# A change to a kernel

A Trainium2 kernel in Tile. Each change is traced through the code before it is run; then its result is given, and at the end why.

## The inputs

From the reference program:

~~~python
D_MODEL = 1024
BATCH = 1
SEQ = 1024
DEPTH = 1
DEC_BATCH = 1
DEC_SEQ = 32
PAST_LEN = 1024
CHUNK = 64
D_ATT = D_MODEL // 2
D_SSM = D_MODEL // 2
D_MIX = D_ATT + D_SSM
N_HEADS = D_ATT // 64
HEAD_DIM = 64
SSM_GROUP = 16
N_SSM_GROUPS = D_SSM // SSM_GROUP
STATE_DIM = 64
Q_BLOCK = 128
EPS = 1e-6
D_IN = 4 * D_ATT + 2 * D_SSM
kernel_name = 'hymba_s5_stickbreaking_stream_step'
~~~

The reference program's inputs, by name, type and shape:

~~~text
x_prompt: float32 [1, 1024, 1024]
x_sample: float32 [1, 32, 1024]
cache_k: float32 [1, 1, 1024, 8, 64]
cache_v: float32 [1, 1, 1024, 8, 64]
state_ssm_re: float32 [1, 1, 32, 64]
state_ssm_im: float32 [1, 1, 32, 64]
ln_g: float32 [1, 1024]
w_in: float32 [1, 1024, 3072]
ssm_a_re: float32 [1, 32, 64]
ssm_a_im: float32 [1, 32, 64]
ssm_log_dt: float32 [1, 32]
ssm_b_re: float32 [1, 32, 64, 16]
ssm_b_im: float32 [1, 32, 64, 16]
ssm_c_re: float32 [1, 32, 16, 64]
ssm_c_im: float32 [1, 32, 16, 64]
ssm_d: float32 [1, 512]
w_glu: float32 [1, 512, 512]
b_glu: float32 [1, 512]
g_att: float32 [1, 512]
g_ssm: float32 [1, 512]
w_out: float32 [1, 1024, 1024]
final_g: float32 [1024]
~~~

## The kernel

This version passes the check below. Parts that the changes do not touch are left out, as marked.

~~~python
import math
from contextlib import ExitStack
import concourse.bass as bass
import concourse.tile as tile
from concourse import mybir
from concourse._compat import with_exitstack
F32 = mybir.dt.float32
F32R = mybir.dt.float32r
BF = mybir.dt.bfloat16
I32 = mybir.dt.int32
AF = mybir.ActivationFunctionType
OP = mybir.AluOpType
D = 1024
TP = 1024
TS = 32
T = TP + TS
H = 8
KT = D // 128
EPS = 1e-6
TC = [(0, 256), (256, 384), (640, 416)]
NM = 416
NCH = 133
NB = 134
NK = 25
RSS = 47
RSW = 60
LEAD = 1
WARM = 9
SQP = ()
SQD = 0
WL = {1: ((1, slice(0, 1)),), 2: ((0, slice(1, 3)), (1, slice(1, 3))), 4: ((0, slice(3, 8)),), 5: ((1, slice(3, 8)),)}
PREP = [("w", 1, slice(0, 1)), ("x", 1), ("w", 0, slice(1, 3)), ("w", 1, slice(1, 3)), ("x", 2), ("p", 3), ("s", 0), ("x", 3), ("w", 0, slice(3, 5)), ("p", 3), ("x", 4), ("w", 1, slice(3, 5)), ("s", 1), ("p", 4), ("x", 5), ("w", 0, slice(5, 8)), ("s", 2), ("p", 5), ("x", 6), ("w", 1, slice(5, 8)), ("x", 7), ("l", 4), ("l", 5), ("p", 60), ("s", 3), ("s", 4), ("s", 5), ("s", 6), ("s", 7)]
PST = 44
TMB = 2
WDVE = 8
OY = 2000.0
OZ = 3000.0
PUT = 1
WAIT = {'md': (0, 0, 4, 2), 'Tm': (10, 14, 7, 8), 'ud': (1, 1, 2, 5), 'ul': (2, 1, 1, 1), 'yd': (1, 2, 2, 2), 'yj': (5, 0, 2, 3), 'W': (5, 2, 1, 1), 'U': (8, 6, 3, 10), 'b': (2, 1, 1, 1), 'S': (1, 1, 1, 1), 'V': (1, 1, 1, 1), 'glu': (11, 11, 10), 'T': (1, 1, 1, 1), 'y': (17, 10, 16, 14), 'gate': (10, 10, 10, 11)}
MAGIC = 12582912.0
TURN = 6.2831845
NEG = -1e30
CW = 1057
RATIO = (2.15, 1.2, 1.35, 1.05, 1.6, 0.7, 1.55, 0.95)
LAG = 2
GPW = (128, 256, 384, 512, 640, 896, 1024)
ST = 2
DY = 1800.0
WY = 500.0
WSTEP = {(1, 1): 0, (2, 1): 256, (2, 5): 512}
DEC = [(2, 1, 3), (3, 0, 1)]
EARLY = (0,)
ORDER = [f"{n}{m}" for n in "us" for m in range(4)] + [f"g{p}" for p in EARLY] + ["q0", "k0", "v0"]
# ... lines 54 to 59 left out
def hymba_step(ctx, tc, xT, xn, w_in, ln_g, kcT, vc, w_glu, b_glu, w_out, g_att, g_ssm, final_g,
# ... lines 61 to 63 left out
    const = ctx.enter_context(tc.tile_pool(name="const", bufs=1))
    big = ctx.enter_context(tc.tile_pool(name="big", bufs=1))
    wst = ctx.enter_context(tc.tile_pool(name="wst", bufs=2))
    dram = ctx.enter_context(tc.tile_pool(name="dram", bufs=1, space=bass.MemoryType.DRAM))
    psum = ctx.enter_context(tc.tile_pool(name="psum", bufs=1, space=bass.MemoryType.PSUM))
    ctx.enter_context(tc.manual_schedule())
    def pt(tag, n):
        return psum.tile([128, 512], F32, name=tag, tag=tag, bufs=n)
    def p_pj():
        return pt("pj", 2)
    def p_z():
        return pt("z", 2)
    def p_tr():
        return pt("tr", 2)
    def p_pv():
        return pt("pv", 2)
    def act(out, in_, f=AF.Copy, **kw):
        nc.scalar.activation(out, in_, f, **kw)
    def tt(out, a, b, op, eng=None):
        (eng or nc.vector).tensor_tensor(out, a, b, op)
    def ts(out, a, s1, s2, o1, o2=None, eng=None):
        if o2 is None:
            (eng or nc.vector).tensor_scalar(out, a, s1, None, o1)
        else:
            (eng or nc.vector).tensor_scalar(out, a, s1, s2, o1, o2)
    lng = const.tile([128, KT], F32, name="lng")
    xh = big.tile([128, KT, T], F32R, name="xh")
    xl = big.tile([128, KT, T], F32R, name="xl")
    raw_t, hi_t, lo_t = {}, {}, {}
    NWC = 24
    def w_load(ci):
        r = wst.tile([128, KT // 2, 128], F32, name="w_raw")
        nc.scalar.dma_start(r, w_in[ci // 2][:, KT // 2 * (ci % 2):KT // 2 * (ci % 2 + 1)])
        raw_t[ci] = r
    def w_split(ci, eng=None):
        if ci % 2 == 0:
            hi_t[ci // 2] = wst.tile([128, KT, 128], F32R, name="w_hi")
            lo_t[ci // 2] = wst.tile([128, KT, 128], F32R, name="w_lo")
        c = slice(KT // 2 * (ci % 2), KT // 2 * (ci % 2 + 1))
        h, l = hi_t[ci // 2][:, c], lo_t[ci // 2][:, c]
        act(h, raw_t[ci])
        tt(l, raw_t.pop(ci), h, OP.subtract, eng or nc.gpsimd)
    U0, GS0 = 0, 4
    V, QK, GA = [[ORDER.index(f"{a}{p}") for p in range(4)] for a in ("v", "q", "g")]
    ident = const.tile([128, 128], F32, name="ident")
    identb = const.tile([128, 128], BF, name="identb")
    maskb = const.tile([128, 160], BF, name="maskb")
    ones = const.tile([128, 1], F32, name="ones")
    nc.vector.memset(ones, 1.0)
    mhalf = const.tile([128, 1], F32, name="mhalf")
    nc.vector.memset(mhalf, -0.5)
    gatt = const.tile([128, 4], F32, name="gatt")
    gssm = const.tile([128, 4], F32, name="gssm")
    bglu = const.tile([128, 4], F32, name="bglu")
    rsA = const.tile([128, 9], F32, name="rsA")
    rsS = const.tile([128, 9], F32, name="rsS")
    Q = {}
    def open_pair0():
        p0 = ctx.enter_context(tc.tile_pool(name="p0", bufs=1))
        Q["A"] = p0.tile([128, TP], F32R, name="qA")
        Q["K"] = p0.tile([128, TP], F32R, name="kA")
        qB[0] = p0.tile([128, TP], F32R, name="qB0")
        kB[0] = p0.tile([128, TP], F32R, name="kB0")
        Q["KL"] = p0.tile([128, TP], F32R, name="kLA")
        kL[0] = p0.tile([128, TP], F32R, name="kL0")
        nc.gpsimd.memset(Q["KL"][64:128].bitcast(F32), 0.0)
        nc.gpsimd.memset(kL[0][0:64].bitcast(F32), 0.0)
        vS[0] = p0.tile([128, 8, 256], F32R, name="vS0")
        for nm in ("BDh", "BDl"):
            Q[nm] = p0.tile([128, 4, 128], F32R, name=nm)
            nc.gpsimd.memset(Q[nm].bitcast(F32), 0.0)
        Q["KSh"] = p0.tile([128, 4, TS], F32R, name="KSh")
        Q["KSl"] = p0.tile([128, 4, TS], F32R, name="KSl")
        Q["p"] = p0
    qB, kB, kL, vS = {}, {}, {}, {}
    kvst = ctx.enter_context(tc.tile_pool(name="kvst", bufs=2))
    ssm_d = dram.tile([128, 4, T], F32, name="ssm_d")
    att_d = dram.tile([128, 4, T], F32, name="att_d")
    gs_d = dram.tile([128, 4, T], F32, name="gs_d")
    tga_d = dram.tile([128, 4, T], F32, name="tga_d")
    yp_d = dram.tile([T, D], F32, name="yp_d")
    vs_d = dram.tile([TS, 4, 128], F32, name="vs_d")
    def rsqrt(out, src, inv_n, t1, t2):
        g = nc.gpsimd
        ts(t1, src, inv_n, EPS, OP.mult, OP.add, g)
        tt(out, t1, mhalf[:t1.shape[0]].to_broadcast(list(t1.shape)), OP.pow, g)
        tt(t2, out, out, OP.mult, g)
        tt(t2, t2, t1, OP.mult, g)
        ts(t2, t2, -0.5, 1.5, OP.mult, OP.add, g)
        tt(out, out, t2, OP.mult, g)
    def sums(rs, sq):
        pp = p_tr()
        s_, a_, b_ = rsc, rst[:, 0], rst[:, 1]
        nc.vector.memset(s_, 1.0)
        for b in range(9):
            n = min(128, T - 128 * b)
            nc.tensor.matmul(pp[:n, b:b + 1], sq[:, 128 * b:128 * b + n], ones,
                             start=True, stop=True)
        nc.vector.tensor_copy(s_[:, 0:8], pp[:, 0:8])
        nc.vector.tensor_copy(s_[0:TS, 8:9], pp[0:TS, 8:9])
        rsqrt(rs, s_, 1.0 / 512, a_, b_)
    s2 = ExitStack()
    ss = s2.enter_context(tc.tile_pool(name="ss", bufs=1))
    pin = ss.tile([128, 3, 16], F32, name="pin")
    mds = [dram.tile([256, 128], F32, name=f"md{i}") for i in range(2)]
    zz = ss.tile([128, 128], F32, name="zz", tag="WT")
    nc.vector.memset(zz, 0.0)
    xTr = xT.rearrange("(k p) t -> p k t", p=128)
    rsx = const.tile([128, T], F32, name="rsx")
    xin = tc.tile_pool(name="xin", bufs=1, side="right")
    xp = xin.__enter__()
    def x_split(k, c=slice(0, T)):
        act(xh[:, k, c], xr[k][:, c], scale=lng[:, k:k + 1])
        nc.vector.scalar_tensor_tensor(xl[:, k, c], xr[k][:, c], lng[:, k:k + 1], xh[:, k, c], OP.mult, OP.subtract)
    def x_sq(k):
        act(xr[k], xr[k], AF.Square)
        if 0 < k < 4:
            tt(xr[0], xr[0], xr[k], OP.add, nc.gpsimd)
        elif k > 4:
            tt(xr[4], xr[4], xr[k], OP.add)
        if k == 7:
            tt(xr[0], xr[0], xr[4], OP.add)
    rsc = const.tile([128, 9], F32, name="rsc")
    rst = const.tile([128, 2, 9], F32, name="rst")
    def x_rs():
# ... lines 189 to 197 left out
        for i, (t0, n) in enumerate(TC):
# ... lines 199 to 203 left out
            act(rsx[:, t0:t0 + n], pb[:, :n])
            done.add(f"rs{i}")
            yield 3 if i == 0 else 1
    def blk(b):
        return min(128, T - 128 * b), slice(128 * b, min(T, 128 * b + 128))
    w01 = [ss.tile([128, KT, 128], F32, name="w01", tag="U", bufs=2) for _ in range(2)]
    def w01_load(c, k, eng=None):
        (eng or nc.sync).dma_start(w01[c][:, k], w_in[c][:, k])
    def w01_split(c, k):
        act(hi_t[c][:, k], w01[c][:, k])
        tt(lo_t[c][:, k], w01[c][:, k], hi_t[c][:, k], OP.subtract)
    P = ss.tile([128, 24, 16], F32, name="P")
    PW = ss.tile([128, 2, 16, 9], F32, name="PW")
    n_p = [0]
    def pv():
        n_p[0] += 1
        return P[:, n_p[0] - 1]
    def stt(out, a, sc, b_, o1, o2):
        nc.vector.scalar_tensor_tensor(out, a, sc, b_, o1, o2)
    def exp_(out, x, t1, t2):
# ... lines 224 to 240 left out
        ki = ss.tile([128, 16], I32, name="ki")
# ... lines 242 to 246 left out
    are, aim, ldt = pin[:, 0], pin[:, 1], pin[:, 2]
    dt, mag, ang, fr, fi, w1, w2, w3, phi, den, x1, x2, sn, cs_, ar1 = [pv() for _ in range(15)]
    def params_a():
        nc.gpsimd.memset(PW[:, 0, :, 0:1], 1.0)
        nc.gpsimd.memset(PW[:, 1, :, 0:1], 0.0)
        yield from exp_(dt, ldt, w1, w2)
        tt(ang, aim, dt, OP.mult)
        yield
# ... lines 255 to 269 left out
        yield
        yield from exp_(mag, w3, w1, w2)
        for src in (mag, m8, m8):
            tt(m8, src, src, OP.mult)
# ... lines 274 to 285 left out
    def some(n):
        for _ in range(n):
            next(pa, None)
    xr = [xp.tile([128, T], F32, name=f"xr{k}") for k in range(KT)]
    for c in range(2):
        hi_t[c] = wst.tile([128, KT, 128], F32R, name="w_hi")
        lo_t[c] = wst.tile([128, KT, 128], F32R, name="w_lo")
# ... lines 293 to 308 left out
    cst = ss.tile([128, 160], F32, name="cst", tag="V", bufs=2)
# ... lines 310 to 321 left out
    for o in PREP:
# ... lines 323 to 330 left out
        else:
            w_load(o[1])
    tasks, done = [], set()
    now = [0]
    def spawn(g):
        tasks.append([0, g])
    def tick():
        now[0] += 1
        for t in list(tasks):
            w = t[0]
            if (w not in done) if isinstance(w, str) else (w > now[0]):
                continue
            try:
                w = next(t[1])
            except StopIteration:
                tasks.remove(t)
                continue
            t[0] = w if isinstance(w, str) else now[0] + w
    def p_c():
        n_b[0] += 1
        return p_pv() if n_b[0] % 3 == 2 else p_pj()
    def after(f, m):
        if m >= 0:
            yield f"{f}{m}"
    n_b = [0]
    later = []
    def run_later():
        for f in list(later):
            f[0] -= 1
            if f[0] <= 0:
                later.remove(f)
                f[1]()
# ... lines 363 to 406 left out
    def put(dst, src):
        later.append([PUT, lambda: nc.sync.dma_start(dst, src)])
    def scaled(i, t0, n, ps, st):
        o = st.tile([128, NM], F32, name="kv_out")
        tt(o[:, :n], ps[:, :n], rsx[:, t0:t0 + n], OP.mult)
        return o
    def flush():
        while later:
            run_later()
# ... lines 416 to 449 left out
    def split_v(p, st):
        def evac(i, t0, n, ps):
            vo = scaled(i, t0, n, ps, st)
            put(vT_out[p * 128:(p + 1) * 128, t0:t0 + n], vo[:, :n])
            def fin():
# ... lines 455 to 463 left out
                if m < n:
                    e = pp[0:TS, nb * 128:(nb + 1) * 128]
                    vn = st.tile([128, NM], F32, name="kv_out")
# ... lines 467 to 470 left out
    def silu(i, t0, n, ps, st, dst):
        zo = scaled(i, t0, n, ps, st)
        sg = st.tile([128, NM], F32, name="kv_out")
        act(sg[:, :n], zo[:, :n], AF.Sigmoid)
        tt(sg[:, :n], sg[:, :n], zo[:, :n], OP.mult)
        put(dst[:, t0:t0 + n], sg[:, :n])
    def ga_evac(p, st):
        def evac(i, t0, n, ps):
            silu(i, t0, n, ps, st, tga_d[:, p])
        return evac
    def stack_v(dst, src):
        for hh in range(2):
            act(dst[:, :, 192 * hh:192 * hh + 64], src[:, :, 64 * hh:64 * hh + 64])
        for hh in range(2):
            tt(dst[:, :, 64 + 64 * hh:128 + 64 * hh], src[:, :, 64 * hh:64 * hh + 64],
               dst[:, :, 192 * hh:192 * hh + 64], OP.subtract)
    def drain(g):
        for _ in g:
            pass
    with ExitStack() as s1:
        Y1 = {}
        def open_y1():
            nc.vector.tensor_copy(identb, ident)
            nc.vector.tensor_copy(maskb, cst)
            xin.__exit__(None, None, None)
            y1 = s1.enter_context(tc.tile_pool(name="y1", bufs=1, side="right"))
            Y1["y"] = y1.tile([128, 4, T], F32, name="y_nat")
            Y1["p"] = y1
            done.add("open")
        h0t = ss.tile([128, 2, 16], F32, name="h0t")
        nc.sync.dma_start(h0t, h0)
        bm = ss.tile([128, 2, 16, 16], F32, name="bm", tag="Y")
        nc.sync.dma_start(bm, bmat)
        dst = ss.tile([128, 32], F32, name="dst")
        nc.sync.dma_start(dst, dsk)
        kidx = ss.tile([128, NK], F32, name="kidx")
        nc.sync.dma_start(kidx, consts_in[:, 288:288 + NK])
        gp = nc.gpsimd
        hpi = ss.tile([128, 1], F32, name="hpi")
        nc.vector.memset(hpi, math.pi / 2)
        def sincos(s_out, c_out, u, t1):
            act(s_out, u, AF.Sin, scale=TURN)
            stt(t1, u, -1.0, u, OP.mult, OP.min)
            act(c_out, t1, AF.Sin, scale=TURN, bias=hpi)
        def cms(ore, oim, ar, ai, br, bi, t, eng=None, conj=False):
            for o, a, b, c, d, f in ((ore, ar, br, ai, bi, conj), (oim, ar, bi, ai, br, not conj)):
                tt(o, a, b, OP.mult, eng)
                yield
                tt(t, c, d, OP.mult, eng)
                yield
                tt(o, o, t, OP.add if f else OP.subtract, eng)
                yield
        def cm(*a):
            for _ in cms(*a):
                pass
        def cmw(out, a, s, b, t):
            n = out.shape[1] // 2
            tt(t, s, b[:, n:3 * n], OP.mult)
            yield
            tt(out, a, b[:, 0:2 * n], OP.mult)
            yield
            tt(out, out, t, OP.add)
            yield
        def cmr(out, a, b, t, conj=False):
            r = [a[:, i:i + 1].to_broadcast(list(b.shape)) for i in range(2)]
            tt(t, r[1], b[:, ::-1], OP.mult)
            yield
            tt(out, r[0], b, OP.mult)
            yield
            for i in range(2):
                tt(out[:, i], out[:, i], t[:, i], OP.add if conj == (i == 0) else OP.subtract)
                yield
        bb = ss.tile([128, 2, 16, 16], F32, name="bb")
        fin = ss.tile([128, 4, 16], F32, name="fin")
        def params_b():
            tt(x1, are, are, OP.mult)
            tt(x2, aim, aim, OP.mult)
            tt(den, x1, x2, OP.add)
            nc.vector.reciprocal(den, den)
            sincos(sn, cs_, phi, x1)
            tt(PW[:, 0, :, 1], mag, cs_, OP.mult)
            tt(PW[:, 1, :, 1], mag, sn, OP.mult)
        def params_c():
            t9 = ss.tile([128, 16, 8], F32, name="t9", tag="Ms")
            for s in (1, 2, 4):
                br = PW[:, 0, :, s:s + 1].to_broadcast([128, 16, s])
                bi = PW[:, 1, :, s:s + 1].to_broadcast([128, 16, s])
                cm(PW[:, 0, :, s + 1:2 * s + 1], PW[:, 1, :, s + 1:2 * s + 1],
                   PW[:, 0, :, 1:s + 1], PW[:, 1, :, 1:s + 1], br, bi, t9[:, :, :s])
        def params_d():
            yield "pb"
            ai1 = PW[:, 1, :, 1]
            ts(ar1, PW[:, 0, :, 1], -1.0, None, OP.add)
            tt(x1, ar1, are, OP.mult)
            tt(x2, ai1, aim, OP.mult)
            tt(sn, ai1, are, OP.mult)
            tt(cs_, ar1, aim, OP.mult)
            tt(x1, x1, x2, OP.add)
            tt(x2, sn, cs_, OP.subtract)
            tt(fr, x1, den, OP.mult)
            tt(fi, x2, den, OP.mult)
            tb = ss.tile([128, 16, 16], F32, name="tb", tag="tW")
            frb = fr[:, :, None].to_broadcast([128, 16, 16])
            fib = fi[:, :, None].to_broadcast([128, 16, 16])
            for _ in cms(bb[:, 0], bb[:, 1], bm[:, 0], bm[:, 1], frb, fib, tb):
                yield 1
            done.add("pd")
        M = {m: {} for m in range(4)}
        RT = ss.tile([128, 2, 16, NK], F32, name="RT")
        def angles():
            u = ss.tile([128, 16, NK], F32, name="ang_u", tag="E")
            v = ss.tile([128, 16, NK], F32, name="ang_v", tag="W")
            sb = [128, 16, NK]
            kb = kidx[:, None, :].to_broadcast(sb)
            yield "pa"
            tt(v, kb, p8[:, :, None].to_broadcast(sb), OP.mult)
            yield 1
            ts(v, v, MAGIC, MAGIC, OP.add, OP.subtract)
            yield 1
            tt(u, kb, ph[:, :, None].to_broadcast(sb), OP.mult)
            yield 1
            tt(u, u, v, OP.subtract)
            yield 1
            tt(v, kb, pl[:, :, None].to_broadcast(sb), OP.mult)
            yield 1
            tt(u, u, v, OP.add)
            yield 1
            ts(u, u, 0.5, -0.5, OP.min, OP.max)
            yield 1
            sincos(RT[:, 1], RT[:, 0], u, v)
            params_b()
            done.add("pb")
            yield 2
            params_c()
            done.add("pc")
        def s_tables(m):
            z = M[m]
            g = slice(4 * m, 4 * m + 4)
            yield from after("V", m - 1)
            yield from after("T", m - 1)
            cb = ss.tile([128, 2, 4, 32], F32, name="cb")
            nc.sync.dma_start(cb, cbd[:, :, g])
            cv = ss.tile([128, 3, 4, 16], F32, name="cv")
            nc.sync.dma_start(cv[:, 0:2], cvec[:, :, g])
            ts(cb[:, 1], cb[:, 1], -1.0, None, OP.mult, None, gp)
            ts(cv[:, 1], cv[:, 1], -1.0, None, OP.mult, None, gp)
            gp.tensor_copy(cv[:, 2], cv[:, 0])
            yield "pc"
            Pm = ss.tile([128, 5, 4, 9], F32, name="Pm")
            act(Pm[:, 0:2], PW[:, 0:1, g].to_broadcast([128, 2, 4, 9]))
            act(Pm[:, 2], PW[:, 1, g], scale=-1.0)
            act(Pm[:, 3], PW[:, 1, g])
            act(Pm[:, 4], PW[:, 1, g], scale=-1.0)
            sh = [128, 8, 8, 16]
            def two(t, i, c=None):
                a = t[:, i:i + 2].rearrange("p r q k -> p (r q) k")
                return (a if c is None else a[:, :, c][:, :, ::-1])[..., None].to_broadcast(sh)
            def three(t):
                return t.rearrange("p r q c -> p (r q) c")[:, :, None, :].to_broadcast([128, 12, 8, 16])
            yield "pd"
            Bm = ss.tile([128, 3, 4, 16], F32, name="Bm")
            act(Bm[:, 0:2], bb[:, :, g])
            act(Bm[:, 2], bb[:, 0, g])
            W = ss.tile([128, 2, 4, 8, 16], F32, name="W")
            t = ss.tile([128, 8, 8, 16], F32, name="tW")
            for _ in cmw(W.rearrange("p r q j c -> p (r q) j c"), two(Pm, 0, slice(0, 8)),
                         two(Pm, 2, slice(0, 8)), three(Bm), t):
                yield 1
            z.update(cb=cb, W=W)
            done.add(f"W{m}")
            FT = ss.tile([128, 3, 4, 8], F32, name="FT")
            act(FT[:, 0:2], RT[:, 0:1, g, 16:24].to_broadcast([128, 2, 4, 8]))
            act(FT[:, 2], RT[:, 1, g, 16:24], scale=-1.0)
            NR = ss.tile([128, 2, 4, 16], F32, name="NR")
            act(NR, RT[:, :, g, 0:16])
            if m == 0:
                yield "rs2"
            yield from after("S", m - 2)
            rot = z["rot"] = ss.tile([128, 2, 4, NB], F32, name="rot", bufs=2)
            ro = rot.rearrange("p r q n -> p (r q) n")[:, :, 0:128].rearrange("p q (a b) -> p q a b", b=16)
            s4 = [128, 4, 8, 16]
            for r, f in ((0, FT[:, 2]), (1, RT[:, 1, g, 16:24])):
                tt(t[:, 4 * r:4 * r + 4], f[..., None].to_broadcast(s4),
                   RT[:, 1 - r, g, None, 0:16].to_broadcast(s4), OP.mult)
                yield 1
            tt(ro, two(FT, 0), NR.rearrange("p r q k -> p (r q) k")[:, :, None, :].to_broadcast(sh), OP.mult)
            yield 1
            tt(ro, ro, t, OP.add)
            yield 1
            act(rot[:, :, :, 128], RT[:, :, g, 24])
            act(rot[:, :, :, 129:NB], RT[:, :, g, 0:5])
            dec = z["dec"] = ss.tile([128, 4, NB], F32, name="dec", bufs=2)
            act(dec, m8[:, g][:, :, None].to_broadcast([128, 4, NB]))
            gp.memset(dec[:, :, 0:1], 0.0)
            gp.memset(dec[:, :, 129:130], 0.0)
            done.add(f"rot{m}")
            yield from after("Y", m - 2)
            V = z["V"] = ss.tile([128, 2, 4, 8, 16], F32, name="V", bufs=2)
            for _ in cmw(V.rearrange("p r q j c -> p (r q) j c"), two(Pm, 0, slice(1, 9)),
                         two(Pm, 3, slice(1, 9)), three(cv), t):
                yield 1
            done.add(f"V{m}")
        def s_mats(m):
            z = M[m]
            yield f"W{m}"
            yield WAIT["W"][m]
            yield from after("B", m - 1)
            W, cb = z["W"], z["cb"]
            WT = ss.tile([128, 2, 4, 128], F32, name="WT")
            for r in range(2):
                pp = p_tr()
                for a in range(4):
                    nc.tensor.transpose(pp[:, a * 128:(a + 1) * 128],
                                        W[:, r, a].rearrange("p j c -> p (j c)"), ident)
                act(WT[:, r], pp.rearrange("p (a b) -> p a b", a=4))
                yield 1
            pm = p_tr()
            for a in range(4):
                o = pm[:, a * 32:(a + 1) * 32]
                nc.tensor.matmul(o, W[:, 0, a].rearrange("p j c -> p (j c)"), cb[:, 0, a],
                                 start=True, stop=False)
                nc.tensor.matmul(o, W[:, 1, a].rearrange("p j c -> p (j c)"), cb[:, 1, a],
                                 start=False, stop=True)
            Ms = ss.tile([128, 16, 8], F32, name="Ms")
            act(Ms, pm[:, :128].rearrange("p (g c) -> p c g", c=16))
            yield 1
            dd = ss.tile([128, 16, 8], F32, name="dd")
            rr = slice(96, 128)
            tt(dd[rr], ident[rr, 112:128][:, :, None].to_broadcast([32, 16, 8]),
               dst[rr, 8 * m:8 * m + 8][:, None, :].to_broadcast([32, 16, 8]), OP.mult)
            tt(Ms[rr], Ms[rr], dd[rr], OP.add)
            md = mds[m % 2]
            if WAIT["md"][m]:
                yield WAIT["md"][m]
            nc.sync.dma_start(md[0:128], Ms.rearrange("p c g -> p (c g)"))
            z["WT"] = WT
            done.add(f"T{m}")
            yield from after("Y", m - TMB)
            yield "open"
            Tm = Y1["p"].tile([128, 8, 128], F32, name="Tm", bufs=TMB)
            if WAIT["Tm"][m]:
                yield WAIT["Tm"][m]
            nc.sync.dma_start(Tm, bass.AP(tensor=md.tensor, offset=md.offset,
                                          ap=[[2048, 8], [128, 16], [2048, 8], [1, 128]]))
            z["Tm"] = Tm
            done.add(f"M{m}")
        def u_store(m, uj):
            if WAIT["ud"][m]:
                yield WAIT["ud"][m]
            UD[m] = dram.tile([8, 128, NCH], F32, name="ud", bufs=4)
            nc.sync.dma_start(UD[m].rearrange("j p n -> p j n"), uj)
            done.add(f"u{m}")
        def u_raw(m):
            uj = ss.tile([128, 8, NCH], F32, name="uj", bufs=2)
            def scale(i, t0, n):
                yield f"rs{i}"
                for o, r, c in parts(t0, n):
                    tt(uj[:, :, o], uj[:, :, o], jn(rsx[:, c]), OP.mult)
                if i == 2:
                    yield from u_store(m, uj)
            def evac(i, t0, n, ps):
                if i == 0:
                    nc.gpsimd.memset(uj[:, :, 128:129], 0.0)
                for o, r, c in parts(t0, n):
                    act(uj[:, :, o], jn(ps[:, r]))
                spawn(scale(i, t0, n))
            return evac
        def parts(t0, n):
            mm = min(n, TP - t0)
            return [(slice(c, c + (e - a) // 8), slice(a, e), slice(t0 + a, t0 + e))
                    for a, e, c in ((0, mm, t0 // 8), (mm, n, 129)) if e > a]
        def jn(a):
            return a.rearrange("p (n j) -> p j n", j=8)
        def u_evac(m):
            uj = None
            def evac(i, t0, n, ps):
                nonlocal uj
                if i == 0:
                    uj = ss.tile([128, 8, NCH], F32, name="uj", bufs=2)
                    nc.gpsimd.memset(uj[:, :, 128:129], 0.0)
                for o, r, c in parts(t0, n):
                    tt(uj[:, :, o], jn(ps[:, r]), jn(rsx[:, c]), OP.mult)
                if i == 2:
                    spawn(u_store(m, uj))
            return evac
        UD = {}
        def u_load(m):
            yield f"u{m}"
            yield from after("Y", m - 2)
            yield WAIT["ul"][m]
            U = ss.tile([128, 8, NCH], F32, name="U", bufs=2)
            nc.sync.dma_start(U, UD[m].rearrange("j (c g) n -> (j c) g n", g=8))
            M[m]["U"] = U
            done.add(f"U{m}")
        def s_states(m):
            z = M[m]
            yield f"U{m}"
            yield WAIT["U"][m]
            yield f"T{m}"
            yield WAIT["T"][m]
            yield from after("Y", m - 2)
            U, WT, rot, dec = z["U"], z["WT"], z["rot"], z["dec"]
            yield "open"
            b = Y1["p"].tile([128, 2, 4, NB], F32, name="bst", bufs=2)
            for a in range(4):
                pb = p_tr()
                for r in range(2):
                    for g2 in range(2):
                        nc.tensor.matmul(pb[g2 * 64:g2 * 64 + 64, r * NCH:(r + 1) * NCH],
                                         WT[:, r, a, g2 * 64:g2 * 64 + 64], U[:, 2 * a + g2],
                                         start=True, stop=True)
                act(b[:, :, a, 1:NB], pb[:, :2 * NCH].rearrange("p (r n) -> p r n", r=2))
                yield 1
            done.add(f"B{m}")
            yield from after("S", m - 1)
            E = ss.tile([128, 2, 4, NB], F32, name="E")
            t = ss.tile([128, 2, 4, NB], F32, name="st_t")
            n1 = slice(1, NB)
            gp.memset(E[:, :, :, 0:1], 0.0)
            yield f"rot{m}"
            yield WAIT["b"][m]
            for _ in cmr(E[..., n1], rot[..., n1], b[..., n1], t[..., n1], True):
                yield 1
            nc.vector.tensor_copy(E[:, :, :, 129], h0t[:, :, 4 * m:4 * m + 4])
            for r in range(2):
                nc.vector.tensor_tensor_scan(E[:, r].rearrange("p a n -> p (a n)"),
                                             dec.rearrange("p a n -> p (a n)"),
                                             E[:, r].rearrange("p a n -> p (a n)"), 0.0,
                                             OP.mult, OP.add)
                yield 1
            for _ in cmr(b, rot, E, t):
                yield 1
            f4 = fin.rearrange("p (s r) g -> p s r g", r=2)
            for i_, n in ((0, 128), (1, 133)):
                act(f4[:, i_, :, 4 * m:4 * m + 4], b[:, :, :, n])
            z["S"] = b
            done.add(f"S{m}")
        def s_out(m):
            z = M[m]
            yield f"S{m}"
            yield f"V{m}"
            yield f"M{m}"
            yield WAIT["S"][m]
            U, Tm, V, S = z["U"], z["Tm"], z["V"], z["S"]
            Tg = Tm.rearrange("p i (c g) -> p (i c) g", g=8)
            Y = ss.tile([128, 8, NCH], F32, name="Y")
            Yv = Y.rearrange("p (a h) n -> p h a n", h=2)
            for a0 in (0, 2):
                py = [p_z(), p_z()]
                for a in (a0, a0 + 1):
                    o = [py[g2][:, (a - a0) * NCH:(a - a0 + 1) * NCH] for g2 in range(2)]
                    for g2 in range(2):
                        nc.tensor.matmul(o[g2], Tg[:, :, 2 * a + g2], U[:, 2 * a + g2], start=True, stop=False)
                    if a == 0:
                        yield WAIT["V"][m]
                    for g2 in range(2):
                        r = slice(64 * g2, 64 * g2 + 64)
                        for ri in range(2):
                            nc.tensor.matmul(o[g2], V[r, ri, a].rearrange("p i c -> p (i c)"),
                                             S[r, ri, a, 0:NCH], start=False, stop=(ri == 1))
                for g2 in range(2):
                    act(Yv[:, g2, a0:a0 + 2], py[g2][:, :2 * NCH].rearrange("p (g n) -> p g n", g=2),
                        AF.Gelu_apprx_tanh)
                yield 1
            yd = dram.tile([128, 8, NCH], F32, name="yd", bufs=2)
            if WAIT["yd"][m]:
                yield WAIT["yd"][m]
            nc.sync.dma_start(yd, Y)
            if WAIT["yj"][m]:
                yield WAIT["yj"][m]
            yj = ss.tile([128, 8, NCH], F32, name="yj", tag="uj", bufs=2)
            nc.sync.dma_start(yj, yd.rearrange("(i c) g n -> (c g) i n", c=16))
            done.add(f"Y{m}")
            yield WAIT["y"][m]
            act(Y1["y"][:, m, 0:TP].rearrange("p (n i) -> p i n", i=8), yj[:, ::-1, 0:128])
            act(Y1["y"][:, m, TP:T].rearrange("p (n i) -> p i n", i=8), yj[:, ::-1, 129:133])
            done.add(f"y{m}")
        def gs_evac(m):
            def evac(i, t0, n, ps):
                put(gs_d[:, m, t0:t0 + n], scaled(i, t0, n, ps, kvst)[:, :n])
            return evac
        ev = {}
        def at_step(slot, k, f, *a):
            ev.setdefault((slot, k), []).append((f, a))
        def slot(i, g):
            for k, _ in enumerate(g):
                tick()
                for f, a in ev.pop((i + k // 24, k % 24), []):
                    f(*a)
            assert not [e for e in ev if e[0] == i], ev
        at_step(RSS // 24, RSS % 24, spawn, x_rs())
        at_step(PST // 24, PST % 24, spawn, angles())
        at_step(PST // 24, PST % 24, spawn, params_d())
        done.add("pa")
        at_step(2, 14, open_y1)
        at_step(0, 23, spawn, s_tables(0))
        for m in range(4):
            at_step(m + 1, 0, spawn, u_load(m))
            at_step(m + 1, 0, spawn, s_mats(m))
            at_step(m + 1, 1, spawn, s_states(m))
            if m < 3:
                at_step(m + 2, 0, spawn, s_tables(m + 1))
            at_step(m + 2, 0, spawn, s_out(m))
        def open_glu():
            yield "y3"
            nc.sync.dma_start(st_out, fin)
            s2.close()
            open_pair0()
            gl = s1.enter_context(tc.tile_pool(name="gl", bufs=1, side="right"))
            G["p"] = gl
            Y1["sq"] = gl.tile([128, T], F32, name="sqS")
            G["h"] = gl.tile([128, 4, 512], F32R, name="wgh")
            G["l"] = gl.tile([128, 4, 512], F32R, name="wgl")
            ra = gl.tile([128, 3, 512], F32, name="wgra", tag="yh")
            rb = gl.tile([128, 1, 512], F32, name="wgrb", tag="yl")
            nc.sync.dma_start(ra, w_glu[:, 0:3])
            nc.sync.dma_start(rb, w_glu[:, 3:4])
            yield 10
            for k in range(4):
                r = ra[:, k] if k < 3 else rb[:, 0]
                act(G["h"][:, k], r)
                tt(G["l"][:, k], r, G["h"][:, k], OP.subtract)
                yield 1
            done.add("G")
        def lag(m):
            f = u_evac(m)
            def g(i, *a):
                yield f"rs{i}"
                yield f"u{m - 2}"
                f(i, *a)
            return lambda *a: spawn(g(*a))
        G = {}
        YH = {}
        def glu_y(i):
            t0, n = TC[i]
            gl = G["p"]
            yh = gl.tile([128, 4, NM], F32R, name="yh")
            yl = gl.tile([128, 4, NM], F32R, name="yl")
            act(yh[:, :, :n], Y1["y"][:, :, t0:t0 + n])
            tt(yl[:, :, :n], Y1["y"][:, :, t0:t0 + n], yh[:, :, :n], OP.subtract)
            YH[i] = yh, yl
        def glu(i):
            yield "G" if i == 0 else f"glu{i - 1}"
            glu_y(i)
            yield WAIT["glu"][i]
            t0, n = TC[i]
            yh, yl = YH[i]
            for m in range(4):
                ps = p_z()
                for k in range(4):
                    for f, (a, b) in enumerate(((G["h"], yh), (G["h"], yl), (G["l"], yh))):
                        nc.tensor.matmul(ps[:, :n], a[:, k, m * 128:(m + 1) * 128], b[:, k, :n],
                                         start=(k == 0 and f == 0), stop=(k == 3 and f == 2))
                sg = G["p"].tile([128, NM], F32, name="sg", bufs=2)
                act(sg[:, :n], ps[:, :n], AF.Sigmoid, bias=bglu[:, m:m + 1])
                yv = Y1["y"][:, m, t0:t0 + n]
                tt(yv, yv, sg[:, :n], OP.mult)
                sq = Y1["sq"][:, t0:t0 + n]
                if m == 0:
                    act(sq, yv, AF.Square)
                else:
                    act(sg[:, :n], yv, AF.Square)
                    tt(sq, sq, sg[:, :n], OP.add, nc.gpsimd)
                yield 2
            done.add(f"glu{i}")
        tg = {}
        def gate_load(m):
            tg[m] = G["p"].tile([128, T], F32, name="gs", tag=("yl", "yh")[m % 2])
            nc.sync.dma_start(tg[m], gs_d[:, m])
        def ssm_gate():
            yield "glu2"
            gate_load(0)
            gate_load(1)
            yield 3
            for m in range(4):
                yv = Y1["y"][:, m]
                nc.vector.scalar_tensor_tensor(yv, yv, gssm[:, m:m + 1], tg[m], OP.mult, OP.mult)
                sg = Y1["p"].tile([128, T], F32, name="sgs", tag="bst", bufs=2)
                act(sg, tg[m], AF.Sigmoid)
                tt(yv, yv, sg, OP.mult, gp)
                put(ssm_d[:, m], yv)
                if m < 2:
                    gate_load(m + 2)
                yield WAIT["gate"][m]
            sums(rsS, Y1["sq"])
        at_step(6, 0, spawn, open_glu())
        for i in range(3):
            at_step(6, 0, spawn, glu(i))
        at_step(6, 0, spawn, ssm_gate())
        def until(f):
            while f not in done:
                assert tasks
                tick()
        b0 = iter((p_z, p_z, p_pv, p_pj, p_pj, p_pv))
        slot(0, proj_first([u_raw(0), u_raw(1)], [lambda: next(b0)()] * 2))
        b2 = iter((p_z, p_z, p_pv))
        slot(2, proj(U0 + 2, lag(2), lambda: next(b2)()))
        slot(3, proj(U0 + 3, lag(3), p_c))
        for m in range(4):
            slot(4 + m, proj(GS0 + m, gs_evac(m), p_c))
        for n, p in enumerate(EARLY):
            slot(8 + n, proj(GA[p], ga_evac(p, kvst), p_c))
        until("G")
        n = 8 + len(EARLY)
        slot(n, proj(QK[0], split_q(0, kvst)))
        slot(n + 1, proj(QK[0] + 1, split_k(0, kvst)))
        slot(n + 2, proj(V[0], split_v(0, kvst)))
        while tasks:
            tick()
        flush()
    p1 = ctx.enter_context(tc.tile_pool(name="p1", bufs=1))
    Q["sqA"] = p1.tile([128, T], F32, name="sqA")
    s3 = ctx.enter_context(ExitStack())
    at = s3.enter_context(tc.tile_pool(name="at", bufs=1))
    qB[1] = at.tile([128, TP], F32R, name="qB1")
    kB[1] = at.tile([128, TP], F32R, name="kB1")
    kL[1] = at.tile([128, TP], F32R, name="kL1")
    nc.gpsimd.memset(kL[1][0:64].bitcast(F32), 0.0)
    vS[1] = at.tile([128, 8, 256], F32R, name="vS1")
    NC_ = 2
    cbuf = [at.tile([128, CW], F32, name=f"cb{i}") for i in range(NC_)]
    for c in cbuf:
        nc.vector.memset(c[:, CW - 1:CW], 1.0)
    n_c = [0]
    attT = {}
    flags = set()
    ratio = [1.0]
    attS = at.tile([128, 4, TS], F32, name="attS")
    SC = 1.0 / 8.0
    def z_tile(mms, width, dst, mask):
        ps = p_z()
        for i, (a, b, nn) in enumerate(mms):
            nc.tensor.matmul(ps[:, :nn], a, b, start=(i == 0), stop=(i == len(mms) - 1 and mask is None))
        if mask is not None:
            nc.tensor.matmul(ps[:, width - mask.shape[1]:width], identb, mask, start=False, stop=True)
        act(dst[0], ps[:, :width], AF.Sigmoid, scale=-SC)
        act(dst[1], ps[:, :width], AF.Sigmoid, scale=SC)
    def beta(n):
        if n <= 512:
            return at.tile([128, 512], F32, name="betaS", bufs=2)
        return at.tile([128, CW - 1], F32, name="betaL", bufs=4)
    def c_tile():
        n_c[0] += 1
        return cbuf[n_c[0] % NC_]
    def s1_unit(p, h, j, out):
        q = Q["A"] if h == 0 else qB[p % 2]
        k = Q["K"] if h == 0 else kB[p % 2]
        kl = Q["KL"] if h == 0 else kL[p % 2]
        nm = 256 * (j + 1)
        fin = None
        for t in (2 * j, 2 * j + 1):
            n = 128 * (t + 1)
            c, be = c_tile(), beta(n if t % 2 else n + 128)
            out.append(be)
            o = CW - 1 - n
            qs = slice(128 * t, 128 * t + 128)
            for s0 in range(0, nm, 512):
                e = min(s0 + 512, max(n, s0 + 256))
                w = min(e, n) - s0
                mms = [(q[:, qs], k[:, s0:e], e - s0), (q[:, qs], kl[:, s0:e], e - s0)]
                z_tile(mms, w, (c[:, o + s0:o + s0 + w], be[:, s0:s0 + w]),
                       maskb[:, 0:128] if s0 + w == n else None)
                if fin is not None:
                    s1_fin(*fin)
                    fin = None
                yield 2 * (e - s0 + 6) / 2.4 + 55
            fin = c, be, n
        s1_fin(*fin)
    def s1_fin(c, be, n):
        o = CW - 1 - n
        cc = c[:, o:CW - 1]
        nc.vector.tensor_tensor_scan(cc[:, ::-1], cc[:, ::-1], cc[:, ::-1], 1.0, OP.mult, OP.bypass)
        tt(be[:, :n], be[:, :n], c[:, o + 1:CW], OP.mult, nc.gpsimd if n in GPW else None)
    st_q = []
    def run_st(n=1):
        for f in st_q:
            f[0] -= n
        while st_q and st_q[0][0] <= 0:
            st_q.pop(0)[1]()
    pvq = []
    n_g = [0, 0]
    n_w = [0]
    def pop_pv():
        _, c, f = pvq.pop(0)
        f()
        return c
    def push_pv(ids, cost, f):
        pvq.append((min(ids), cost, f))
        c = 0.0
        while len(pvq) > LAG:
            c += pop_pv()
        return c
    def w_tiles():
        n_w[0] += 1
        while any(i <= n_w[0] - 3 for i, _, _ in pvq):
            pop_pv()
        return (at.tile([128, 512], F32R, name="wth", bufs=3), at.tile([128, 512], F32R, name="wtl", bufs=3))
    def wt_split(pp, c0, n, nk=128):
        wh, wl = w_tiles()
        if c0:
            for w in (wh, wl):
                nc.gpsimd.memset(w[:, 0:c0].bitcast(F32), 0.0)
        act(wh[:nk, c0:n], pp[:nk, c0:n])
        tt(wl[:nk, c0:n], pp[:nk, c0:n], wh[:nk, c0:n], OP.subtract)
        return wh, wl
    def s3_unit(p, h, j, ba, bb_):
# ... lines 1077 to 1079 left out
        if h == 1:
# ... lines 1081 to 1083 left out
            tg = at.tile([128, 256], F32, name="tg", bufs=2)
            nc.sync.dma_start(tg, tga_d[:, p, 256 * j:256 * j + 256])
        def pv_mm(blocks, wh, wl):
            def f():
                if st["n"] == 0:
                    st["ps"] = p_pv()
                for kb, c0 in blocks:
                    for w in (wh, wl):
                        nc.tensor.matmul(st["ps"][:, 0:256], vs[:, kb, 128 * h:128 * h + 128], w[:, c0:c0 + 256],
                                         start=(st["n"] == 0), stop=(st["n"] == 2 * nblk - 1))
                        st["n"] += 1
                if st["n"] == 2 * nblk:
                    end()
            return f
        def end():
            if h == 0:
                attT[p, j] = at.tile([128, 256], F32, name="attT", bufs=4)
# ... lines 1101 to 1130 left out
    def chain(*gs):
        for g in gs:
            r = yield from g
        return r
    kraw = {}
    def k_load(qd, i):
        p = 2 * qd + i % 2
        kraw[i] = at.tile([128, 512], F32, name="kc_raw", bufs=2)
        nc.sync.dma_start(kraw[i], kcT[p * 128:(p + 1) * 128, 512 * (i // 2):512 * (i // 2) + 512])
    def v_load(qd, i):
        kraw[i] = at.tile([128, 2, 256], F32, name="kc_raw", bufs=2)
        if i == 4:
            nc.sync.dma_start(kraw[i][0:TS, 0], vs_d[:, 2 * qd:2 * qd + 2].rearrange("k p c -> k (p c)"))
            return
        nc.sync.dma_start(kraw[i], vc[256 * i:256 * i + 256, 256 * qd:256 * qd + 256]
                          .rearrange("(b k) c -> k b c", k=128))
    def decode_s1(qd, out):
        c, be = c_tile(), beta(CW - 1)
        out.append(be)
        sp = {}
        def split(i):
            sp[i] = w_tiles()
            kr = kraw.pop(i)
            act(sp[i][0], kr)
            tt(sp[i][1], kr, sp[i][0], OP.subtract)
            if i < 2:
                k_load(qd, i + 2)
            else:
                v_load(qd, i - 2)
# ... lines 1160 to 1183 left out
    def decode_s3(qd, be):
        st = {"n": 0}
        def mm(blocks, wh, wl, vh, vl, nk, last=False):
            def f():
# ... lines 1188 to 1195 left out
                if last:
                    R = kvst.tile([128, NM], F32, name="kv_out")
# ... lines 1198 to 1202 left out
        def end():
            pp = p_tr()
            nc.tensor.transpose(pp[0:64, 0:128], st["R"][:, 0:64], ident)
            pr = pp[0:64, 0:128].rearrange("p (a h q) -> p h a q", h=2, q=32)
            for h in range(2):
                act(attS[64 * h:64 * h + 64, 2 * qd:2 * qd + 2], pr[:, h])
            for p in (2 * qd, 2 * qd + 1):
                a = attS[:, p]
                add_sq(p, slice(TP, T), a)
                nc.vector.scalar_tensor_tensor(a, a, gatt[:, p:p + 1], tgs[:, p % 2], OP.mult, OP.mult)
                nc.sync.dma_start(att_d[:, p, TP:T], a)
            flags.add(f"dec{qd}")
        tgs = at.tile([128, 2, TS], F32, name="tgs")
# ... lines 1216 to 1244 left out
    def pipeline():
# ... lines 1246 to 1252 left out
        live = []
        def tail(u, out):
            if u[0] == "dec":
                yield from decode_s3(u[1], out[0])
            else:
                yield from s3_unit(*u, *out)
        for i, u in enumerate(units + [None, None]):
            out = []
# ... lines 1261 to 1303 left out
    def add_sq(p, c, a):
        s = Q["sqA"]
        if p == 0:
            act(s[:, c], a, AF.Square)
        else:
            t = kvst.tile([128, NM], F32, name="kv_out")
            n = c.stop - c.start
            act(t[:, :n], a, AF.Square)
            tt(s[:, c], s[:, c], t[:, :n], OP.add, nc.gpsimd)
    def flag(f):
        flags.add(f)
        yield 0.0
    def need(f):
        flush()
        yield f
# ... lines 1319 to 1348 left out
    def wout_load(k):
        if k % 4 in (1, 2):
            wr[k] = wst.tile([128, D], F32, name="wraw2", tag=("w_hi", "w_lo")[k % 4 - 1])
            nc.sync.dma_start(wr[k], w_out[:, k])
            return
        for c in range(2):
            wr[k, c] = wst.tile([128, 512], F32, name="w_raw")
            nc.sync.dma_start(wr[k, c], w_out[:, k, 512 * c:512 * c + 512])
    def wout_split(k):
        full = wr.pop(k, None)
        for c in range(2):
            cs = slice(512 * c, 512 * c + 512)
            r = full[:, cs] if full is not None else wr.pop((k, c))
            act(xh[:, k, cs], r)
            tt(xl[:, k, cs], r, xh[:, k, cs], OP.subtract, nc.gpsimd if c else None)
            yield WY
    HALF = (slice(0, 512), slice(512, 1024))
    LAST = (slice(0, 512), slice(512, 768), slice(768, 1024))
    B = {}
    def open_out():
        p0 = Q["p"]
        B["O"] = p0.tile([128, 2, 4, 128], F32, name="O", tag="kL0")
        B["x"] = [p0.tile([128, D], F32, name=f"x{i}", tag=t) for i, t in enumerate(("qB0", "kB0"))]
    def open_x():
        x = Q["p"].tile([128, 2, D], F32, name="x23", tag="vS0")
        B["x"] += [x[:, 0], x[:, 1]]
    def o_load(d, b, B=B, i=None):
        n, tsl = blk(b)
        i = b if i is None else i
        nc.sync.dma_start(B["O"][:, i % 2, :, :n], d[:, :, tsl])
    def x_load_(d, b, B=B, i=None):
        n, tsl = blk(b)
        i = b if i is None else i
        nc.sync.dma_start(B["x"][i % 4][:n], d[tsl])
    def out_split(b, B=B, i=None):
        n, _ = blk(b)
        i = b if i is None else i
        o, S = B["O"][:, i % 2, :, :n], B["S"][i % 2]
        h, l = (S[:, 0], S[:, 1]) if n == 128 else (S[:, 0, :, 0:n], S[:, 0, :, n:2 * n])
        act(h, o)
        tt(l, o, h, OP.subtract)
    def out_half(br, rs, b, bank, B=B, i=None):
# ... lines 1391 to 1393 left out
        for cs in HALF if n == 128 else LAST:
# ... lines 1395 to 1410 left out
            if br and n < 128:
                t = wst.tile([128, 512], F32, name="w_raw")
                act(t[:n, :m], ps[n:2 * n, :m])
                nc.vector.scalar_tensor_tensor(o, t[:n, :m], r, o, OP.mult, OP.add)
    def piece(t, c0):
        n = t.shape[2]
        cs = slice(c0, c0 + n)
        for k, e in ((0, None), (2, nc.gpsimd)):
            act(xh[:, 4 + k:6 + k, cs], t[:, k:k + 2])
            tt(xl[:, 4 + k:6 + k, cs], t[:, k:k + 2], xh[:, 4 + k:6 + k, cs], OP.subtract, e)
    def piece_load(c0, n, tag):
        t = wst.tile([128, 4, n], F32, name="wraw4", tag=tag)
        nc.sync.dma_start(t, w_out[:, 4:8, c0:c0 + n])
        wr[c0] = t, c0
    def wout_pre():
        for c0, n, tag in ((0, 256, "w_hi"), (256, 256, "w_lo"), (512, 128, "w_raw"), (640, 128, "w_raw")):
            piece_load(c0, n, tag)
        yield 0.0
    def wout_step(i, k):
        if i:
            out_early()
        if (i, k) in WSTEP:
            piece(*wr.pop(WSTEP[i, k]))
    def out_early():
        if "S1_2" in flags and "O" not in B:
            open_out()
            for i in range(2):
                o_load(ssm_d, order[i], B, i)
                x_load_(xn, order[i], B, i)
    def wout_ssm():
        out_early()
        yield OY
        piece_load(768, 256, "w_hi")
        B["S"] = [wst.tile([128, 2, 4, 128], F32R, name=f"S{i}", tag=t) for i, t in ((0, "w_hi"), (1, "w_lo"))]
        out_split(order[0], B, 0)
        yield OZ
    order = (6, 7, 0, 1, 4, 5, 2, 3, 8)
    def ssm_half():
        for i, b in enumerate(order):
# ... lines 1450 to 1455 left out
            for k, c in enumerate(out_half(1, rsS, b, p_pj, B, i)):
# ... lines 1457 to 1461 left out
                if k == 3:
# ... lines 1463 to 1468 left out
                    if i < 4:
                        yield from wout_split(i)
                    if i < 3:
                        wout_load(i + 1)
        ssm_store(8)
    def ssm_store(i):
        n, tsl = blk(order[i])
        nc.sync.dma_start(yp_d[tsl], B["x"][i % 4][:n])
    def gate(p, **kw):
        return [] if p in EARLY else [proj(GA[p], ga_evac(p, kvst), **kw)]
    def qk(p, **kw):
        return [need(f"A{p - 1}"), proj(QK[p], split_q(p, kvst)), proj(QK[p] + 1, split_k(p, kvst), **kw),
                flag(f"qkv{p}")]
# ... lines 1482 to 1495 left out
    with ExitStack() as s4:
        ou = s4.enter_context(tc.tile_pool(name="ou", bufs=1))
        gf = ou.tile([128, D], F32, name="gf")
        C = {"O": Q["p"].tile([128, 2, 4, 128], F32, name="O", tag="qA"),
             "S": [Q["p"].tile([128, 2, 4, 128], F32R, name="S0", tag="kA"),
                   ou.tile([128, 2, 4, 128], F32R, name="S1")],
             "x": [ou.tile([128, D], F32, name=f"x{i}") for i in range(4)]}
        def loads(i):
            o_load(att_d, order[i], C, i)
            x_load_(yp_d, order[i], C, i)
        def norm_sum(i):
            b = order[i]
            n, tsl = blk(b)
            pp = p_tr()
            nc.tensor.matmul(pp[:n, 0:1], Q["sqA"][:, tsl], ones, start=True, stop=True)
            nc.vector.tensor_copy(rsc[:n, b:b + 1], pp[:n, 0:1])
            rsqrt(rsA[:n, b:b + 1], rsc[:n, b:b + 1], 1.0 / 512, rst[:n, 0, b:b + 1], rst[:n, 1, b:b + 1])
        R = {}
        def norm(i, c):
            n, _ = blk(order[i])
            pieces = HALF if n == 128 else LAST
            if c == 0:
                R[i] = ou.tile([128, 4], F32, name="s2_", bufs=2)
# ... lines 1519 to 1521 left out
            sq = ou.tile([128, 512], F32, name="sqy", bufs=2)
# ... lines 1523 to 1536 left out
        def scale(i, cs=slice(0, D)):
            n, _ = blk(order[i])
            y = C["x"][i % 4][:n, cs]
            nc.vector.scalar_tensor_tensor(y, y, R[i][:n, 1:2], gf[:n, cs], OP.mult, OP.mult)
        def store(i, cs=slice(0, D)):
            n, tsl = blk(order[i])
            nc.sync.dma_start(y_out[tsl, cs], C["x"][i % 4][:n, cs])
        n_o = [0]
        def bank():
            n_o[0] += 1
            return p_z() if n_o[0] % 2 else p_pj()
# ... lines 1548 to 1594 left out
def _layout(i):
    import numpy as np
    f = np.float32
    A = {k: np.asarray(v) for k, v in i.items()}
# ... lines 1599 to 1637 left out
_OUTS = [("y_out", (T, D)), ("kT_out", (512, T)), ("vT_out", (512, T)), ("st_out", (128, 4, 16))]
def kernel(**inputs):
    import numpy as np
    import concourse.bacc as bacc
    from concourse.bass_utils import run_bass_kernel_spmd
    nc = bacc.Bacc("TRN2", target_bir_lowering=False, num_devices=1)
    arrays, args = {}, []
    for name, a in _layout(inputs).items():
        a = np.ascontiguousarray(a)
        arrays[f"in_{name}"] = a
        args.append(nc.dram_tensor(f"in_{name}", a.shape, mybir.dt.from_np(a.dtype), kind="ExternalInput").ap())
    for name, shape in _OUTS:
        args.append(nc.dram_tensor(name, shape, F32, kind="ExternalOutput").ap())
# ... lines 1651 to 1661 left out
~~~

## The check

Each version is built for the chip and then run in the instruction-level simulator with its race detector on. The run must end, and the outputs must be finite and agree with the reference within bounds. A version can fail by a data race, a semaphore race, a deadlock, NaN or inf, wrong values, a read of memory that it has not written, or a refusal by the build. The simulator fills memory that was never written with NaN and refuses most reads of bytes that still belong to an earlier tile. Tile gives a tile its slot at its first write; tiles of one tag take their slots in the order in which the code first writes them, while other ready work may be reordered; a deadlock over slots is found when the kernel is built. The race detector takes semaphore waits and drains, with what follows from them, as order. Queue order serves between TensorE's matmuls and transposes, except in the row-tile case below; on another engine it does not order a compute instruction's write after an earlier compute instruction's read, whatever the distance. It also counts as data races, when nothing orders them, two engines on one PSUM bank and 32-partition quadrant, reads included; two matmuls from different row tiles of one tiling mode into one bank and quadrant; and two Pool instructions in which different Q7 cores both read or both write the same 16 partitions, the cores being counted from each operand's start partition. A wait on an engine's compute instruction covers its earlier compute instructions. Most reads of SBUF or PSUM bytes last written under another tensor's name are refused, padding included.

## Change 1, to the kernel above

~~~diff
--- before.py
+++ after.py
@@ -717,8 +717,10 @@
         def u_store(m, uj):
             if WAIT["ud"][m]:
                 yield WAIT["ud"][m]
-            UD[m] = dram.tile([8, 128, NCH], F32, name="ud", bufs=4)
-            nc.sync.dma_start(UD[m].rearrange("j p n -> p j n"), uj)
+            yield from after("Y", m - 2)
+            U = ss.tile([128, 8, NCH], F32, name="U", bufs=2)
+            nc.sync.dma_start(U.rearrange("(j c) g n -> j c g n", c=16), uj.rearrange("(c g) j n -> j c g n", g=8))
+            M[m]["U"] = U
             done.add(f"u{m}")
         def u_raw(m):
             uj = ss.tile([128, 8, NCH], F32, name="uj", bufs=2)
@@ -753,18 +755,9 @@
                 if i == 2:
                     spawn(u_store(m, uj))
             return evac
-        UD = {}
-        def u_load(m):
-            yield f"u{m}"
-            yield from after("Y", m - 2)
-            yield WAIT["ul"][m]
-            U = ss.tile([128, 8, NCH], F32, name="U", bufs=2)
-            nc.sync.dma_start(U, UD[m].rearrange("j (c g) n -> (j c) g n", g=8))
-            M[m]["U"] = U
-            done.add(f"U{m}")
         def s_states(m):
             z = M[m]
-            yield f"U{m}"
+            yield f"u{m}"
             yield WAIT["U"][m]
             yield f"T{m}"
             yield WAIT["T"][m]
@@ -832,14 +825,10 @@
                     act(Yv[:, g2, a0:a0 + 2], py[g2][:, :2 * NCH].rearrange("p (g n) -> p g n", g=2),
                         AF.Gelu_apprx_tanh)
                 yield 1
-            yd = dram.tile([128, 8, NCH], F32, name="yd", bufs=2)
             if WAIT["yd"][m]:
                 yield WAIT["yd"][m]
-            nc.sync.dma_start(yd, Y)
-            if WAIT["yj"][m]:
-                yield WAIT["yj"][m]
             yj = ss.tile([128, 8, NCH], F32, name="yj", tag="uj", bufs=2)
-            nc.sync.dma_start(yj, yd.rearrange("(i c) g n -> (c g) i n", c=16))
+            nc.sync.dma_start(yj.rearrange("(c g) i n -> i c g n", g=8), Y.rearrange("(i c) g n -> i c g n", c=16))
             done.add(f"Y{m}")
             yield WAIT["y"][m]
             act(Y1["y"][:, m, 0:TP].rearrange("p (n i) -> p i n", i=8), yj[:, ::-1, 0:128])
@@ -865,7 +854,6 @@
         at_step(2, 14, open_y1)
         at_step(0, 23, spawn, s_tables(0))
         for m in range(4):
-            at_step(m + 1, 0, spawn, u_load(m))
             at_step(m + 1, 0, spawn, s_mats(m))
             at_step(m + 1, 1, spawn, s_states(m))
             if m < 3:
~~~

### Trace

1. The diff, hunk by hunk.
 - `u_store`: the DRAM tile `ud` (4 bufs) and its store go. After `after("Y", m - 2)`, a tile `U` (SBUF, tag "U", 2 bufs) is written by one `nc.sync` DMA straight from `uj`, both sides rearranged to `[8, 16, 8, 133]`. `M[m]["U"]` is set, then `u{m}`.
 - `u_load` and `UD` go, with `U{m}` and `WAIT["ul"]`; `s_states` now waits on `u{m}`.
 - `s_out`: DRAM tile `yd` and the `yj` wait go; `yj` (tag "uj", 2 bufs) is filled by a direct DMA from `Y`.
 - `at_step(m + 1, 0, spawn, u_load(m))` goes.

2. Shapes and index maps. `U` has partition j*16+c, with free axes g, n. `uj` has partition c*8+g, with free axes j, n. The old route was `ud[j, p, n]` with p = c*8+g, read as `(j c) g n`. Both give U[j*16+c, g, n] = uj[c*8+g, j, n], so the intended permutation is unchanged. For `yj`, old and new both read Y[i*16+c, g, n] into yj[c*8+g, i, n]. The intended mapping holds on this side too.

3. Are the patterns legal for a DMA on SBUF? The `U` view has j stepping 16 partitions in dim 0 and c stepping 1 partition in dim 1. The `uj` view has j stepping 133 elements along the free axis in dim 0, with c and g stepping 8 and 1 partitions in dims 1 and 2. The Trainium skill's DMA page states that an SBUF-side pattern whose non-leading dim steps whole partitions builds and runs but mis-addresses, because the partition comes from dim 0 only; the compiler refuses only the plain transposed form. So this is a real fault in the data, or possibly a refusal for the `uj` side, where dim 0 is not the partition at all. Which of these the builder or simulator shows is not settled by any printed line. Noted, and carried on.

4. Tag "U". `w01` takes both slots first; `U0` and `U1` follow once the `w01` readers in `w01_split` are through. `U2` is requested after `Y0`, by when `U0`'s readers (`s_states(0)` and the matmuls of `s_out(0)`) have been written. `U3` follows `Y1` likewise. No cycle arises within tag "U" itself.

5. Tag "uj", 2 slots. Who asks, and who releases? `u_raw(0)` and `u_raw(1)` take both slots. `u_store(0)` and `u_store(1)` have m-2 < 0, so `after` yields nothing, and their DMAs release uj0 and uj1. `lag(2)` yields `u0` and then evaluates `uj` for m=2; `lag(3)` yields `u1` and does so for m=3. Thus uj2 and uj3 take the two slots again.

6. Releases of uj2 and uj3. Formerly `u_store(2)` wrote to DRAM after only `WAIT["ud"]`, and the wait on `Y{m-2}` stood in `u_load`, after `uj` had been read. Now the only copying read of uj2 stands behind `yield from after("Y", 0)`, and that of uj3 behind `Y1`.

7. Who sets `Y0`? `s_out(0)` runs `yj = ss.tile(..., tag="uj", bufs=2)`, then the DMA that writes `yj`, then `done.add(f"Y{m}")`. So yj0 must get a "uj" slot by a write that stands in the code before `u_store(2)`'s DMA. If uj2 and uj3 are both written earlier, yj0 waits for uj2's or uj3's reader, and both readers are later, on the same sync queue. It is a cycle provided the order is uj2, uj3, yj0.

8. Is that the order? Ticks are counted as 24 per slot, with `proj_first` taking slots 0 and 1. Its yields are left out, as are those of `proj`, so this is an estimate. `angles` starts at step 44. With eight yields of 1 it reaches `pb` near 53; `params_d` adds six yields, `pd` near 60; `cmw` in `s_tables(0)` adds three, so `W0` near 63.

9. From `W0`: `WAIT["W"][0]` is 5, then two transposes and one evacuation, giving `T0` near 72. `s_mats` then waits `WAIT["Tm"][0]` = 10, giving `M0` near 82. `s_states(0)` needs `T0`, then four `pb` steps, `WAIT["b"][0]` = 2, four yields of `cmr`, two scans, four more of `cmr`: `S0` near 89. `s_out(0)` adds 1 + 1 + 1 + 1 and `WAIT["yd"][0]` = 1, so yj0 comes near 95, around the end of slot 3.

10. uj3 is taken at chunk i=0 of `slot(3, ...)`, which starts near tick 72. If `proj` walks chunk by chunk with eight k-steps, its evacuation falls near 81, and `u1` is done long before (after `rs2`, with `WAIT["ud"][1]` = 1). uj2 comes a slot earlier. Both precede yj0 by a clear margin for uj2 and about 14 ticks for uj3. The removed `WAIT["yj"][0]` = 5 brings yj0 earlier, but not across that gap.

11. Correction to step 7's condition: could yj0 come before uj3? Then yj0 would take uj1's released slot and `u_store(2)` would follow `Y0`, with no cycle at that place. Only `proj` evacuating chunk 0 at the very end of slot 3 would allow it, and its body is not printed. The estimate favours the cycle.

12. Other places. `gp.memset(uj[:, :, 128:129])` still fills column 128, so all 133 columns of `uj` are written before the copy. `Y` is fully written by the `Yv` activations over a0 = 0 and 2. The `Y` to `yj` DMA has the partition-step form of step 3 again: its `Y` side puts c in dim 1, and its `yj` side steps partitions by 8 in dim 1.

13. Weighing. Forecast: the build should find the slot cycle, with yj0 waiting for uj2's slot while uj2's reader waits, by code order, for `Y0`, which follows yj0. Step 3's partition patterns are a second fault; whether they would show as a refusal, perhaps ahead of the cycle, or as wrong or stale data is not settled here. The skill's statement that such patterns build ranks the deadlock first.

Verdict before the run: it deadlocks (chance of passing: 7 in 100).

### Result

The version deadlocked.

~~~text
DeadlockException: Deadlock detected!
Tile yj_1064 (needed by I-1065, InstDMACopy from kernel.py::831) is waiting for a slot of tag 'uj' of pool 'ss' (bufs=2); all of that tag's slots are held by uj_652, uj_851.
If the tiles on a line above must be live at the same time, raise bufs= for their tag or give some of them another tag.
  line 1639, in kernel: with tile.TileContext(nc) as tc:
~~~

## Trying a fix

Steps 6 and 7 found this: `yj_1064`, needed by I-1065, is likely yj0; holders `uj_652` and `uj_851` are likely uj2 and uj3. `yj` needs another tag, with `bst` reuse gated on `y{m - 2}`. Step 3's partition patterns, in both copies, become per-block DMAs.

~~~diff
--- before.py
+++ after.py
@@ -720,5 +720,6 @@
             yield from after("Y", m - 2)
             U = ss.tile([128, 8, NCH], F32, name="U", bufs=2)
-            nc.sync.dma_start(U.rearrange("(j c) g n -> j c g n", c=16), uj.rearrange("(c g) j n -> j c g n", g=8))
+            for j in range(8):
+                nc.sync.dma_start(U[16 * j:16 * j + 16], uj[:, j])
             M[m]["U"] = U
             done.add(f"u{m}")
@@ -762,5 +763,5 @@
             yield f"T{m}"
             yield WAIT["T"][m]
-            yield from after("Y", m - 2)
+            yield from after("y", m - 2)
             U, WT, rot, dec = z["U"], z["WT"], z["rot"], z["dec"]
             yield "open"
@@ -828,6 +829,7 @@
             if WAIT["yd"][m]:
                 yield WAIT["yd"][m]
-            yj = ss.tile([128, 8, NCH], F32, name="yj", tag="uj", bufs=2)
-            nc.sync.dma_start(yj.rearrange("(c g) i n -> i c g n", g=8), Y.rearrange("(i c) g n -> i c g n", c=16))
+            yj = Y1["p"].tile([128, 8, NCH], F32, name="yj", tag="bst", bufs=2)
+            for i in range(8):
+                nc.sync.dma_start(yj[:, i], Y[16 * i:16 * i + 16])
             done.add(f"Y{m}")
             yield WAIT["y"][m]
~~~

`yj` of 4256 bytes fits a `bst` slot of 4288, so no space is added. Each yj takes a slot after its own `bst` is read, and `bst` m + 2 follows `y{m}`, so at most two are live. Tag `uj` then holds only uj tiles. The per-block DMAs pair [16, 8, 133] with [128, 133] in the same element order; a shape check could refuse that, though the `Tm` load already pairs unequal ranks. Later states could also expose another ordering fault. Chance of passing: 70 in 100.

The patched version passed the check.

The run confirms that the cycle is gone and that, in the simulator, the per-block copies give the right data; the patched version was not run on a chip. The patch cures the fault. It adds order: `s_states(m)` for m = 2 and 3 waits for `y{m - 2}`, past the copy of `yj`, because `yj` shares `bst`. No run tested the per-block loops or that wait alone.

## Why change 1 failed

The deciding rule is in the check's text: a tile gets its slot at its first write, and tiles of one tag are first written in code order. Where `tc.manual_schedule()` fixes the order of both on one queue, a read that frees a slot must therefore not wait for a flag set after a later tile of that tag needs it, if no other slot of the tag can come free for that tile. The flags only set the code order: here the DMA that reads `uj` for m = 2 came to stand after the DMA that first writes `yj` for m = 0, both on `nc.sync` under `tc.manual_schedule()`. In the earlier kernel `u_store` sent `uj` to DRAM after `WAIT["ud"]` alone, and the wait on Y stood in `u_load`, after that read.

On a chip. The build stops while the instructions are being ordered, so no program exists and nothing reaches a chip.

The trace in hindsight. Step 6 decided it, with step 7 closing the cycle. Step 8's "eight yields of 1" is false: `angles` has seven after `yield "pa"`. Step 9's "two transposes and one evacuation" is false: two groups of four transposes and three `act` evacuations come before `T0`; the three yields still give about 71. Steps 8, 10 and 11 rested on the unprinted `proj` and `proj_first`; the message settles the order, since two `uj` tiles hold the slots when `yj` needs one. It also settles step 13's doubt over which fault shows first. The partition-stepping patterns of steps 3 and 12 never ran, as the build stopped first; the patched version replaces them with copies per block from `uj[:, j]` and `Y[16 * i:16 * i + 16]`.

To carry over. When a wait is moved ahead of the read that frees a pool tile, check whether the flag waited for is set only after another tile of the same tag has been first written, and count the slots live at that moment.
